# A change to a kernel

A Trainium2 kernel in Tile. Each change is traced through the code before it is run; then its result is given, and at the end why.

## The inputs

From the reference program:

~~~python
D_MODEL = 1024
BATCH = 1
SEQ = 512
DEPTH = 2
D_FF = 2816
EPS = 1e-6
N_EVEN = (DEPTH + 1) // 2
N_ODD = DEPTH // 2
GLA_HEADS = 4
GLA_VAL = D_MODEL // 2
GLA_DV = GLA_VAL // GLA_HEADS
GLA_DK = GLA_DV // 2
GLA_KEY = GLA_HEADS * GLA_DK
GLA_GATE_RANK = 16
GLA_TAU = 16.0
GLA_CHUNK = 64
POOL_WINDOWS = (2, 4, 8, 16)
POOL_GROUPS = 4
POOL_WIDTH = D_MODEL // 2
POOL_GDIM = POOL_WIDTH // POOL_GROUPS
IN0_WIDTH = 2 * GLA_KEY + 2 * GLA_VAL + GLA_GATE_RANK + POOL_WIDTH
NSA_HDIM = 64
NSA_HEADS = D_MODEL // NSA_HDIM
NSA_KV_GROUPS = 2
NSA_HPG = NSA_HEADS // NSA_KV_GROUPS
NSA_KV = NSA_KV_GROUPS * NSA_HDIM
CMP_BLOCK = 32
CMP_STRIDE = 16
CMP_HIDDEN = 256
SLC_BLOCK = 64
SLC_TOP = 16
WINDOW = 512
Q_BLOCK = 128
IN1_WIDTH = NSA_HEADS * NSA_HDIM + 6 * NSA_KV + 3 * NSA_HEADS
NEG = -1e30
FORCE = 1e4
kernel_name = "hybrid_gla_pool_nsa_macaron"
_first_inputs = setup_inputs
~~~

The reference program's inputs, by name, type and shape:

~~~text
x: float32 [1, 512, 1024]
norm_ffn1: float32 [2, 1024]
ffn1_wg: float32 [2, 1024, 2816]
ffn1_wu: float32 [2, 1024, 2816]
ffn1_wd: float32 [2, 2816, 1024]
norm_mix: float32 [2, 1024]
norm_ffn2: float32 [2, 1024]
ffn2_wg: float32 [2, 1024, 2816]
ffn2_wu: float32 [2, 1024, 2816]
ffn2_wd: float32 [2, 2816, 1024]
a_w_in: float32 [1, 1024, 2064]
a_gate_w2: float32 [1, 16, 256]
a_gate_b: float32 [1, 256]
a_gla_norm: float32 [1, 128]
a_pool_w: float32 [1, 4, 128, 128]
a_pool_scale: float32 [1, 512]
a_w_out: float32 [1, 1024, 1024]
c_w_in: float32 [1, 1024, 1840]
c_cmp_pe: float32 [1, 32, 64]
c_cmpk_w1: float32 [1, 2048, 256]
c_cmpk_w2: float32 [1, 256, 64]
c_cmpv_w1: float32 [1, 2048, 256]
c_cmpv_w2: float32 [1, 256, 64]
c_w_out: float32 [1, 1024, 1024]
final_norm: float32 [1024]
~~~

## The kernel

This version passes the check below. Parts that the changes do not touch are left out, as marked.

~~~python
from contextlib import ExitStack
import concourse.bass as bass
import concourse.tile as tile
from concourse import mybir
F32 = mybir.dt.float32
F32R = mybir.dt.float32r
BF = mybir.dt.bfloat16
U32 = mybir.dt.uint32
AF = mybir.ActivationFunctionType
OP = mybir.AluOpType
AX = mybir.AxisListType
PSUM = bass.MemoryType.PSUM
T = 512
D = 1024
F = 2816
KB = D // 128
FB = F // 128
PARTS = (8, 7, 7)
EPS = 1e-6
C_GATEB, C_GLAN, C_POOLS, C_VANY, C_ROWM, C_PE, C_W2, C_RC = 56, 58, 59, 63, 64, 66, 82, 338
N_VEC = 402
NRAW = 3
VPART = (0, 3, 6, 8)
def unit_shapes():
    out = []
    def ffn(j):
        f0 = 0
        for p, n in enumerate(PARTS):
            for f in range(f0, f0 + n):
                out.append((("g", j, f), 1024, True))
                out.append((("u", j, f), 1024, True))
            for d in range(KB):
                out.append((("d", j, p, d), n * 128, True))
            f0 += n
# ... lines 35 to 61 left out
def build(tc, a, stages=None):
    nc = tc.nc
    ctx = ExitStack()
    with ctx:
        _build(ctx, tc, nc, a, stages)
def _build(ctx, tc, nc, a, stages):
    if stages is None:
        stages = ("f0", "m0", "f1", "f2", "m1", "f3", "fin")
    pool = lambda name, bufs=1, **kw: tc.tile_pool(name=name, bufs=bufs, **kw)
    cst = ctx.enter_context(pool("cst"))
    res = ctx.enter_context(pool("res"))
    xp = ctx.enter_context(pool("xp", 8))
    wp = ctx.enter_context(pool("wp", 3))
    npl = ctx.enter_context(pool("npl", 1))
    ctx.enter_context(tc.manual_schedule())
    V, S, P, TE = nc.vector, nc.scalar, nc.gpsimd, nc.tensor
    f32 = lambda ap: ap.bitcast(F32)
    h = []
    for k in range(KB):
        t = res.tile([128, T], F32, name=f"h{k}")
        h.append(t)
    vec = cst.tile([128, N_VEC], F32, name="vec")
    ident = cst.tile([128, 128], F32, name="ident")
    ones = cst.tile([128, 128], F32, name="ones")
    mhalf = cst.tile([128, 4], F32, name="mhalf")
    V.memset(ones, 1.0)
    zero = cst.tile([128, 64], F32, name="zero")
    V.memset(zero, 0.0)
    V.memset(mhalf, -0.5)
    ones_r = cst.tile([128, 128], F32R, name="ones_r")
    V.tensor_copy(ones_r, ones)
    warm = cst.tile([1, 1], F32, name="warm")
    S.activation(warm, ones[0:1, 0:1], AF.Silu)
    units = [u for u in unit_shapes()]
    def used(key):
        if key[0] in ("g", "u", "d"):
            return f"f{key[1]}" in stages
        if key[0] in ("kc", "vc", "ks", "kw", "vsw", "w1", "qq", "co"):
            return "m1" in stages
        return "m0" in stages
    offs, off = [], 0
    for key, n, sp in units:
# ... lines 104 to 106 left out
    class Stream:
        def __init__(self):
            self.i = self.nd = self.ncv = 0
            self.pool_lo = False
            self.raw, self.hi, self.lo = {}, {}, {}
        def dma_parts(self, parts):
            key, n, sp = units[sel[0]]
            t = wp.tile([128, 1024], F32, name="wr", bufs=NRAW)
            src = bass.AP(tensor=a["wts"].tensor, offset=a["wts"].offset + offs[sel[0]], ap=[[n, 128], [1, n]])
            self.raw[0] = t
            self.nd = 1
            for c in range(parts):
                c = slice(n * c // parts, n * (c + 1) // parts)
                nc.sync.dma_start(t[:, c], src[:, c])
                yield
        def dma(self, upto):
            while self.nd < min(upto, len(sel)):
                j = self.nd
                if j >= NRAW:
                    o = j - NRAW
                    if o >= (self.ncv if units[sel[o]][2] else self.i):
                        return
                key, n, sp = units[sel[j]]
                t = wp.tile([128, 1024], F32, name="wr", bufs=NRAW)
                src = bass.AP(tensor=a["wts"].tensor, offset=a["wts"].offset + offs[sel[j]],
                              ap=[[n, 128], [1, n]])
                nc.sync.dma_start(t[:, :n], src)
                self.raw[j] = t
                self.nd += 1
        def half(self, c0, w=512):
            j = self.ncv
            if j >= len(sel):
                return
            key, n, sp = units[sel[j]]
            if c0 + w >= 1024:
                self.ncv += 1
            if sp and c0 < n:
                if c0 == 0:
                    self.hi[j] = wp.tile([128, 1024], F32R, name="wh")
                    self.lo[j] = wp.tile([128, 1024], F32R, name="wl")
                hi, lo, c = self.hi[j], self.lo[j], slice(c0, min(c0 + w, n))
                if key[0] == "gr":
                    q = hi[:, 0:384].rearrange("p (a b) -> p a b", b=48)
                    r = self.raw[j][:, 0:128].rearrange("p (a b) -> p a b", b=16)
                    S.activation(q[:, :, 0:16], r, AF.Copy)
                    S.activation(q[:, :, 16:32], zero[:, None, 0:16].to_broadcast([128, 8, 16]), AF.Copy)
                    V.tensor_sub(q[:, :, 32:48], r, f32(q[:, :, 0:16]))
                    return
                S.activation(hi[:, c], self.raw[j][:, c], AF.Copy)
                if self.pool_lo:
                    P.tensor_tensor(lo[:, c], self.raw[j][:, c], f32(hi[:, c]), op=OP.subtract)
                else:
                    V.tensor_sub(lo[:, c], self.raw[j][:, c], f32(hi[:, c]))
        def conv(self, upto):
            while self.ncv < min(upto, len(sel)):
                self.half(0)
                self.half(512)
        def next(self, *key):
            j = self.i
            assert units[sel[j]][0] == key, (units[sel[j]][0], key)
            self.i += 1
            self.dma(j + 1)
            self.conv(j + 1)
            return self.hi.pop(j, None), self.lo.pop(j, None), self.raw.pop(j)
        def pump(self, ahead=2):
            self.dma(self.i + ahead)
            self.conv(self.i + ahead)
            self.dma(self.i + 5)
    W = Stream()
    class Norm:
        def __init__(self, gi):
            self.gi = gi
            self.xh, self.xl = [None] * KB, [None] * KB
            self.ssum = npl.tile([128, T], F32, name="ssum")
            self.n = 0
        def split(self, k):
            g = vec[:, self.gi * 8 + k:self.gi * 8 + k + 1]
            xh = xp.tile([128, T], F32R, name="xh")
            xl = xp.tile([128, T], F32R, name="xl")
            S.activation(xh, h[k], AF.Copy, scale=g)
            V.scalar_tensor_tensor(xl, h[k], g, f32(xh), op0=OP.mult, op1=OP.subtract)
            self.xh[k], self.xl[k] = xh, xl
        def square(self, k, eng=P):
            if self.n == 0:
                S.activation(self.ssum, h[k], AF.Square)
            else:
                sq = npl.tile([128, T], F32, name="sq", bufs=2)
                S.activation(sq, h[k], AF.Square)
                eng.tensor_tensor(self.ssum, self.ssum, sq, op=OP.add)
            self.n += 1
        def add(self, k):
            self.split(k)
            self.square(k)
        def add_final(self, k, c):
            g = vec[:, self.gi * 8 + k:self.gi * 8 + k + 1]
            if k < KB - 1:
                self.square(k)
                S.activation(h[k], h[k], AF.Copy, scale=g)
                return
            if c.start == 0:
                self.last = npl.tile([128, T], F32, name="sq", bufs=2)
                self.hg = npl.tile([128, T], F32, name="rstd")
            S.activation(self.last[:, c], h[k][:, c], AF.Square)
            if c.stop == T:
                V.tensor_scalar(self.hg, h[k], g, None, op0=OP.mult)
        def finish1(self, ps):
            self.rcol = rms_cols(self.ssum, 1.0 / D, ps)
            self.dg = rms_diag(self.rcol)
        def finish2(self, ps):
            self.rstd = rms_rows(self.dg, ps, npl, "rstd", 1)
            return self.rstd
    def rms_cols(ssum, scale, ps):
        for i in range(4):
            TE.matmul(ps[:, i:i + 1], ssum[:, i * 128:(i + 1) * 128], ones[:, 0:1], start=True, stop=True)
        var = npl.tile([128, 4], F32, name="var", bufs=2)
        V.tensor_scalar(var, ps[:, 0:4], scale, EPS, op0=OP.mult, op1=OP.add)
        rc = npl.tile([128, 4], F32, name="rc", bufs=2)
        P.tensor_tensor(rc, var, mhalf, op=OP.pow)
        return rc
    def rms_diag(rc):
        hi = npl.tile([128, T], F32R, name="dgh")
        lo = npl.tile([128, T], F32R, name="dgl")
        dg = npl.tile([128, T], F32, name="sq", bufs=2)
        for i in range(4):
            V.tensor_scalar(dg[:, i * 128:(i + 1) * 128], ident, rc[:, i:i + 1], None, op0=OP.mult)
        S.activation(hi, dg, AF.Copy)
        V.tensor_sub(lo, dg, f32(hi))
        return hi, lo
    def rms_rows(dg, ps, pool_, name, bufs):
        TE.matmul(ps, ones_r, dg[0], start=True, stop=False)
        TE.matmul(ps, ones_r, dg[1], start=False, stop=True)
        t = pool_.tile([128, T], F32, name=name, bufs=bufs)
        S.activation(t, ps, AF.Copy)
        return t
    def mm3(out, wh, wl, xh, xl, first, last):
        TE.matmul(out, wh, xh, start=first, stop=False)
        TE.matmul(out, wh, xl, start=False, stop=False)
        TE.matmul(out, wl, xh, start=False, stop=last)
    def proj(out, w, nm, ncol=128, mid=None):
        hi, lo, _ = w
        for k in range(KB):
            if k == 6 and mid:
                mid()
            mm3(out, hi[:, k * ncol:(k + 1) * ncol], lo[:, k * ncol:(k + 1) * ncol],
                nm.xh[k], nm.xl[k], k == 0, k == KB - 1)
    def ffn(j, nm, nxt, split=True, first=False):
        with ExitStack() as c:
# ... lines 254 to 257 left out
            for p, n in enumerate(PARTS):
                ah, al = [], []
                wait = []
                def gate(pg):
                    t1 = wk.tile([128, T], F32, name="t1")
                    V.tensor_mul(t1, pg, nm.rstd)
                    sg = wk.tile([128, T], F32, name="sg")
                    S.activation(sg, t1, AF.Silu)
                    return sg
                def act(pu, sg):
                    t2 = wk.tile([128, T], F32, name="t2")
                    V.tensor_mul(t2, pu, nm.rstd)
                    av = wk.tile([128, T], F32, name="av")
                    V.tensor_mul(av, sg, t2)
                    ahi = ap_.tile([128, T], F32R, name="ahi")
                    alo = ap_.tile([128, T], F32R, name="alo")
                    S.activation(ahi, av, AF.Copy)
                    V.tensor_sub(alo, av, f32(ahi))
                    ah.append(ahi)
                    al.append(alo)
                def norm(step):
                    pn = ps.tile([128, T], F32, name="pn", bufs=1)
                    if step:
                        nm.finish2(pn)
                    else:
                        nm.finish1(pn)
                f1 = 1 if first else 0
                for f in range(f0, f0 + n):
                    pg = ps.tile([128, T], F32, name="pg")
# ... lines 287 to 291 left out
                    pu = ps.tile([128, T], F32, name="pu")
                    proj(pu, W.next("u", j, f), nm, mid=(lambda: norm(1)) if f == f1 else None)
                    wait.append((pg, pu, sg))
                    if f < f1:
# ... lines 296 to 298 left out
                        continue
                    for n_, (g_, u_, s_) in enumerate(wait):
                        s_ = s_ or gate(g_)
                        if n_ == 0:
# ... lines 303 to 306 left out
                for d in range(KB):
                    pd = ps.tile([128, T], F32, name="pd")
# ... lines 309 to 320 left out
    def mixer0(nm, nxt):
        with ExitStack() as c:
# ... lines 323 to 326 left out
            cmask = sb.tile([128, 128], F32, name="cmask")
            nc.sync.dma_start(cmask, a["gmask"])
            gw2 = sb.tile([48, 256], F32, name="gw2")
            nc.sync.dma_start(gw2, a["gw2"])
            one_c = sb.tile([128, 1], F32, name="one_c")
            V.memset(one_c, 1.0)
            smask = se.tile([128, T], F32, name="smask")
# ... lines 334 to 336 left out
            for i in range(4):
                t = sb.tile([128, T], F32, name=f"attT{i}")
                P.memset(t, 0.0)
                attT.append(t)
            def pj():
                return ps.tile([128, T], F32, name="pj", bufs=2)
            def at():
                return ps.tile([128, T], F32, name="at", bufs=2)
            pgr = ps.tile([128, T], F32, name="po", bufs=3)
# ... lines 346 to 357 left out
            grT = se.tile([48, T], F32, name="grT")
            V.tensor_mul(grT, pgr[0:48, :], rstd[0:48, :])
            kT, qT = [], []
            def evac(name, p, scale=None):
                t = se.tile([128, T], F32, name=name)
                if scale is None:
                    V.tensor_mul(t, p, rstd)
                else:
                    V.scalar_tensor_tensor(t, p, scale, rstd, op0=OP.mult, op1=OP.mult)
                return t
# ... lines 368 to 375 left out
            for b in range(2):
                pz = at()
                TE.matmul(pz, gw2[:, b * 128:(b + 1) * 128], grT, start=True, stop=True)
                z = sb.tile([128, T], F32, name="w", bufs=5)
                S.activation(z, pz, AF.Identity, bias=vec[:, C_GATEB + b:C_GATEB + b + 1])
                na = sb.tile([128, T], F32, name="w", bufs=5)
# ... lines 382 to 384 left out
            for b in range(2):
# ... lines 386 to 388 left out
                bt = se.tile([128, T], F32, name=f"bT{b}")
# ... lines 390 to 399 left out
            for b in range(2):
                e = sb.tile([128, T], F32, name="w", bufs=5)
                S.activation(e, bT[b], AF.Exp, scale=1.0 / 16)
                qd = sb.tile([128, T], F32, name=f"qd{b}")
                V.tensor_mul(qd, qT[b], e)
                e2 = sb.tile([128, T], F32, name="w", bufs=5)
                S.activation(e2, bT[b], AF.Exp, scale=-1.0 / 16)
                ki = sb.tile([128, T], F32, name=f"ki{b}")
                V.tensor_mul(ki, kT[b], e2)
                bv = bT[b].rearrange("p (c t) -> p c t", t=64)
                df = sb.tile([128, T], F32, name="w", bufs=5)
# ... lines 411 to 413 left out
                ke = se.tile([128, T], F32, name=f"ke{b}")
                V.tensor_mul(ke, kT[b], df)
                dc = sb.tile([128, 8], F32, name=f"dc{b}")
# ... lines 417 to 421 left out
            def att(hd):
                b, r = divmod(hd, 2)
                p = at()
                for tb in range(4):
                    s = slice(tb * 128, (tb + 1) * 128)
                    TE.matmul(p[:, s], kinv[b][r * 64:(r + 1) * 64, s], qdec[b][r * 64:(r + 1) * 64, s],
                              start=True, stop=True)
                V.copy_predicated(attT[hd].rearrange("p (c t) -> p c t", t=128),
                                  cmask.bitcast(U32)[:, None, :].to_broadcast([128, 4, 128]),
                                  p.rearrange("p (c t) -> p c t", t=128))
            vt = []
            pv = [ps.tile([128, T], F32, name="po", bufs=3) for _ in range(3)] + [pj()]
# ... lines 434 to 445 left out
            for tb in range(4):
                t = sb.tile([128, T], F32, name=f"vt{tb}")
# ... lines 448 to 450 left out
            def kend_t():
                for b in range(2):
                    p = at()
                    for tb in range(4):
                        TE.transpose(p[:, tb * 128:(tb + 1) * 128], kend[b][:, tb * 128:(tb + 1) * 128], ident)
                    t = sb.tile([128, T], F32, name=f"kt{b}")
                    S.activation(t, p, AF.Copy)
                    ketok.append(t)
# ... lines 459 to 461 left out
            pwr = sb.tile([128, 512], F32, name="w", bufs=5)
            nc.sync.dma_start(pwr, a["poolw"])
            pwh = sl.tile([128, 512], F32R, name="pwh")
            pwl = sl.tile([128, 512], F32R, name="pwl")
# ... lines 466 to 468 left out
            for i in range(2):
                t = sl.tile([128, 16 + T], F32, name=f"pp{i}")
                P.memset(t[:, :16], 0.0)
                pp.append(t)
            wsum = [sl.tile([128, 16 + T], F32, name=f"wsum{i}") for i in range(4)]
# ... lines 474 to 476 left out
            def gproj(i):
                p = pj()
                proj(p, W.next("gg", i), nm)
                t = sb.tile([128, T], F32, name="w", bufs=5)
                V.tensor_mul(t, p, rstd)
                sg[i] = sl.tile([128, T], F32, name="sg", bufs=2)
                S.activation(sg[i], t, AF.Silu)
                W.pump()
            mh, ml = [None] * KB, [None] * KB
            win = {}
            def pproj(i):
                p = pj()
                proj(p, W.next("p", i), nm)
                x = pp[i % 2]
                V.tensor_mul(x[:, 16:], p, rstd)
                src, step = x, 1
                for q in range(i + 1):
                    dst = wsum[2 + i % 2] if q == i else wsum[q % 2]
                    P.tensor_tensor(dst[:, 16:], src[:, 16:], src[:, 16 - step:16 - step + T], op=OP.add)
                    src, step = dst, step * 2
                win[i] = (x, src)
                W.pump()
            def pmean(i):
                x, src = win[i]
                t = sb.tile([128, T], F32, name="w", bufs=5)
                V.scalar_tensor_tensor(t, src[:, 16:], 1.0 / (2 << i), x[:, 16:], op0=OP.mult, op1=OP.subtract)
                t2 = sb.tile([128, 16], F32, name="pd2", bufs=2)
                V.tensor_mul(t2, src[:, 16:32], vec[:, C_RC + 16 * i:C_RC + 16 * i + 16])
                V.tensor_sub(t[:, :16], t2, x[:, 16:32])
                ph = sl.tile([128, T], F32R, name="ph")
                pl = sl.tile([128, T], F32R, name="pl")
                S.activation(ph, t, AF.Copy)
                V.tensor_sub(pl, t, f32(ph))
                win[i] = (ph, pl)
            def pmat(i):
                ph, pl = win[i]
                hi, lo = pwh, pwl
                po = pj()
                mm3(po, hi[:, i * 128:(i + 1) * 128], lo[:, i * 128:(i + 1) * 128], ph, pl, True, True)
                sc = vec[:, C_POOLS + i:C_POOLS + i + 1]
                mh[4 + i] = sl.tile([128, T], F32R, name=f"mh{4 + i}")
                ml[4 + i] = sl.tile([128, T], F32R, name=f"ml{4 + i}")
                S.activation(mh[4 + i], po, AF.Copy, scale=sc)
                V.scalar_tensor_tensor(ml[4 + i], po, sc, f32(mh[4 + i]), op0=OP.mult, op1=OP.subtract)
            st = []
            def states(b):
                s = sb.tile([128, 7, 128], F32, name=f"S{b}")
# ... lines 524 to 540 left out
            def o_head(hd):
                b, r = divmod(hd, 2)
                p = ps.tile([128, T], F32, name="po", bufs=3)
# ... lines 544 to 551 left out
                sq = sl.tile([128, T], F32, name="osq")
                S.activation(sq, p, AF.Square)
                og[hd] = (p, sq)
            def o_sum(hd):
                og[hd] += (rms_cols(og[hd][1], 1.0 / 128, at()),)
            def o_diag(hd):
                og[hd] += (rms_diag(og[hd][2]),)
            def o_norm(hd):
                r_ = rms_rows(og[hd][3], ps.tile([128, T], F32, name="pn", bufs=1), sb, "w", 5)
                V.tensor_mul(attT[hd], og[hd][0], r_)
            def o_gate(*hds):
                for hd in hds:
                    t = attT[hd]
                    V.scalar_tensor_tensor(t, t, vec[:, C_GLAN:C_GLAN + 1], sg[hd], op0=OP.mult, op1=OP.mult)
                    mh[hd] = sl.tile([128, T], F32R, name=f"mh{hd}")
                    ml[hd] = sl.tile([128, T], F32R, name=f"ml{hd}")
                    S.activation(mh[hd], t, AF.Copy)
                for hd in hds:
                    V.tensor_sub(ml[hd], attT[hd], f32(mh[hd]))
# ... lines 571 to 606 left out
            o_gate(3)
            def out(d, pd, w, ks_):
                hi, lo, _ = w
                for k in ks_:
                    mm3(pd, hi[:, k * 128:(k + 1) * 128], lo[:, k * 128:(k + 1) * 128], mh[k], ml[k], k == 7, k == 3)
            pds = [(pj(), W.next("ao", 0))]
            out(0, *pds[0], (7, 6, 5, 4, 0, 1, 2))
            W.pump()
            pds.append((pj(), W.next("ao", 1)))
            out(1, *pds[1], (7, 6, 5, 4, 0, 1, 2))
            for d in range(KB):
                if d < 2:
                    pd = pds[d][0]
                    out(d, *pds[d], (3,))
                else:
                    pd = pj()
                    out(d, pd, W.next("ao", d), (7, 6, 5, 4, 0, 1, 2, 3))
                V.tensor_add(h[d], pd, h[d])
                nxt.add(d)
                if d:
                    W.pump()
    def mixer1(nm, nxt):
        with ExitStack() as c:
            sb = c.enter_context(pool("m1s", 1, reuse_waits="tile"))
            kA, kB, VS, V3, KC, VC = {}, {}, {}, {}, {}, {}
            kcr, vcr = {}, {}
            gts = sb.tile([128, 4, 16, 3], F32, name="gts")
            identb = sb.tile([128, 128], BF, name="identb")
            V.tensor_copy(identb, ident)
            negb = sb.tile([128, 128], BF, name="negb")
            VSa = sb.tile([128, 4, 4, 192], F32R, name="VS")
            S.activation(VSa[:, :, :, 128:192].rearrange("p a b c -> p (a b) c"),
                         zero[:, None, :].to_broadcast([128, 16, 64]), AF.Copy)
            V3a = sb.tile([128, 4, 128], F32, name="V3")
            P.memset(V3a[:, :, 64:128], 0.0)
            for br in range(2):
                for g in range(2):
                    kA[br, g] = sb.tile([128, T], F32R, name=f"kA{br}{g}")
                    kB[br, g] = sb.tile([68, T], F32R, name=f"kB{br}{g}")
                    P.dma_start(kB[br, g][64:68, :], a["keyrows"])
                    VS[br, g], V3[br, g] = VSa[:, 2 * br + g], V3a[:, 2 * br + g]
            for g in range(2):
                KC[g] = sb.tile([128, 2, 32], F32, name=f"KC{g}")
                P.memset(KC[g], 0.0)
                for hh in range(2):
                    VC[g, hh] = sb.tile([128, 128], F32R, name=f"VC{g}{hh}")
            op_ = c.enter_context(pool("m1o", 1, reuse_waits="tile"))
            o = [op_.tile([128, T], F32, name=f"o{m}") for m in range(KB)]
            aq = c.enter_context(pool("m1u", 1, reuse_waits="tile"))
            qst, bias, qp = {}, {}, {}
            def qload(m):
                t = aq.tile([128, 4, 2, 32], F32, name="cb", bufs=2)
                nc.sync.dma_start(t, a["cbias"][m])
                bias[m] = t
                qb = []
                for hh in range(2):
                    b_ = aq.tile([68, T], F32R, name="qB", bufs=4)
                    P.dma_start(b_[64:68, :], a["qrows"][2 * m + hh])
                    qb.append(b_)
                qst[m] = [None, None, qb]
            def qproj(m, k, bank=None):
                if k == 0:
                    qp[m] = (bank or ps.tile([128, T], F32, name="X"), W.next("qq", m))
                p, (hi, lo, _) = qp[m]
                mm3(p, hi[:, k * 128:(k + 1) * 128], lo[:, k * 128:(k + 1) * 128], nm.xh[k], nm.xl[k],
                    k == 0, k == KB - 1)
            def qevac(m, step):
                if step == 0:
                    qf = aq.tile([128, T], F32, name="qf", bufs=2)
                    V.scalar_tensor_tensor(qf, qp.pop(m)[0], 0.125, nm.rstd, op0=OP.mult, op1=OP.mult)
                    qst[m][0], qst[m][1] = qf, []
                    return
                hh, step = divmod(step - 1, 3)
                r, r2 = slice(hh * 64, hh * 64 + 64), slice(64 - hh * 64, 128 - hh * 64)
                if step == 0:
                    qst[m][1].append(aq.tile([128, T], F32R, name="qA", bufs=3))
                    S.activation(qst[m][1][hh][r, :], qst[m][0][r, :], AF.Copy)
                    return
                t = qst[m][1][hh]
# ... lines 686 to 689 left out
                else:
                    S.activation(qst[m][2][hh][0:64, :], f32(t[r, :]), AF.Copy)
            pvs = {}
            def values(tb, part, bank=None):
                if part == 0:
                    pvs[tb] = bank or ps.tile([128, T], F32, name="O", bufs=2)
                p = pvs[tb]
                hi, lo, _ = vsw[part]
                for k in range(VPART[part], VPART[part + 1]):
                    c = slice((k - VPART[part]) * 304, (k - VPART[part] + 1) * 304)
                    xh, xl = nm.xh[k][:, tb * 128:(tb + 1) * 128], nm.xl[k][:, tb * 128:(tb + 1) * 128]
                    mm3(p[:, 0:304], xh, xl, hi[:, c], lo[:, c], k == 0, k == KB - 1)
            def values_out(tb):
                p, rc = pvs.pop(tb), rcol[:, tb:tb + 1]
                src = p[:, 0:256].rearrange("p (a b) -> p a b", b=64)
                S.activation(VSa[:, :, tb, 64:128], src, AF.Copy, scale=rc)
                S.activation(gts[:, tb].rearrange("p b c -> p (b c)"), p[:, 256:304], AF.Tanh,
                             scale=rhalf[:, tb:tb + 1])
                if tb == 3:
                    S.activation(V3a[:, :, 0:64], src, AF.Copy, scale=rc)
                V.scalar_tensor_tensor(VSa[:, :, tb, 0:64], src, rc, f32(VSa[:, :, tb, 64:128]),
                                       op0=OP.mult, op1=OP.subtract)
            with ExitStack() as c2:
                s2 = c2.enter_context(pool("m1t", 1, reuse_waits="tile"))
                ps = c2.enter_context(pool("m1p", 2, space=PSUM, reuse_waits="tile"))
                neg = s2.tile([128, 128], F32, name="neg")
                nc.sync.dma_start(neg, a["neg"])
                R, Z = {}, {}
                def pj():
                    return ps.tile([128, T], F32, name="pj", bufs=4)
                def pn():
                    return ps.tile([128, T], F32, name="pn", bufs=2)
                def relay(nmx, p):
                    r = s2.tile([128, 2, 32, 8], F32, name="R" + nmx)
                    for par in range(2):
                        for g in range(2):
                            view = lambda x: x[g * 64:(g + 1) * 64, :].rearrange(
                                "p (n r two) -> p n r two", r=8, two=2)[:, :, :, par]
                            V.tensor_mul(r[par * 64:(par + 1) * 64, g], view(p), view(rstd))
                    R[nmx] = r
                def windows(nmx):
                    z = s2.tile([128, 16, 2, 31], F32, name="Z" + nmx)
                    for s in range(2):
                        V.tensor_add(z[:, 8 * s:8 * s + 8],
                                     R[nmx][:, :, s:s + 31, :].rearrange("p g n r -> p r g n"),
                                     vec[:, C_PE + 8 * s:C_PE + 8 * s + 8][:, :, None, None]
                                     .to_broadcast([128, 8, 2, 31]))
                    Z[nmx] = z
                pn0 = pn()
                pkc = pj()
                proj(pkc, W.next("kc"), nm)
                nm.finish1(pn0)
                W.pump()
                pvc = pj()
                proj(pvc, W.next("vc"), nm)
                rstd = nm.finish2(pn())
                rcol = nm.rcol
                rhalf = s2.tile([128, 4], F32, name="rhalf")
# ... lines 748 to 750 left out
                V.tensor_copy(negb, neg)
                W.pump()
                relay("v", pvc)
                windows("v")
                def keys(br, key):
                    p = pj()
                    proj(p, W.next(key), nm)
                    W.pump(3)
                    kf = s2.tile([128, T], F32, name="kf", bufs=2)
                    V.tensor_mul(kf, p, rstd)
                    k2 = s2.tile([64, T], F32, name="k2", bufs=2)
# ... lines 762 to 768 left out
                def hidden(wi, nmx, i0):
                    if i0 == 0:
                        hbank[wi] = pn()
                    ph = hbank[wi]
                    for i in range(i0, i0 + 2):
                        _, _, raw = W.next("w1", wi, i)
                        for q in range(4):
                            kt = 4 * i + q
                            TE.matmul(ph[0:62, 0:256], Z[nmx][:, kt].rearrange("p a b -> p (a b)"),
                                      raw[:, q * 256:(q + 1) * 256], start=kt == 0, stop=kt == 15)
                        W.pump()
                def gelu(wi):
                    ph = hbank[wi]
                    x = s2.tile([62, 256], F32, name="gx", bufs=2)
                    V.tensor_copy(x, ph[0:62, 0:256])
                    u = aq.tile([62, 256], F32, name="gu", bufs=2)
                    V.tensor_mul(u, x, x)
                    V.tensor_scalar(u, u, 0.044715, 1.0, op0=OP.mult, op1=OP.add)
                    V.tensor_mul(u, u, x)
                    S.activation(u, u, AF.Tanh, scale=0.7978845608028654)
                    V.tensor_scalar(u, u, 1.0, 0.5, op0=OP.add, op1=OP.mult)
                    V.tensor_mul(u, u, x)
                    hid.append(u)
# ... lines 792 to 797 left out
                for k in range(KB):
                    qproj(0, k, bank)
                W.pump()
                gelu(0)
                for e in range(4):
# ... lines 803 to 805 left out
                for part in range(3):
                    vsw.append(W.next("vsw", part))
                    for tb in (3, 2, 1, 0) if part else range(4):
                        if part == 0:
# ... lines 810 to 814 left out
                    if part < 2:
                        W.pump()
                    if part == 0:
                        hidden(1, "v", 2)
                        for e in range(4, 7):
                            qevac(0, e)
                        gelu(1)
                V.tensor_scalar(gts, gts, 0.5, 0.5, op0=OP.mult, op1=OP.add)
                V.tensor_scalar(gts[:, 0, :, 0], gts[:, 0, :, 0], vec[:, C_VANY:C_VANY + 1], None, op0=OP.mult)
                warm = s2.tile([1, 1], F32, name="warm")
                S.activation(warm, zero[0:1, 0:1], AF.Exp)
            hk = aq.tile([128, 2, 64], F32, name="hk")
            hv = aq.tile([128, 2, 2, 4, 32], F32, name="hv")
            P.memset(hv, 0.0)
            def cmp_weights(i):
                pk = ps.tile([128, T], F32, name="T", bufs=2)
# ... lines 831 to 843 left out
                if i == 0:
# ... lines 845 to 850 left out
                    for g in range(2):
                        S.activation(KC[g][64:128, 1, 0:31], pk[0:64, g * 31:(g + 1) * 31], AF.Copy)
                    return
                g = i - 1
# ... lines 855 to 859 left out
                for hh in range(2):
                    S.activation(VC[g, hh][:, 0:64], pk[:, 0:64], AF.Copy, scale=rm[hh])
                for hh in range(2):
                    V.scalar_tensor_tensor(VC[g, hh][:, 64:128], pk[:, 0:64], rm[hh], f32(VC[g, hh][:, 0:64]),
# ... lines 864 to 867 left out
            OFF = (0, 128, 384, 768)
            JX = ((0, 1), (2,), (3,))
            Pt, St, Sb, PT, ob = {}, {}, {}, {}, {}
            def scores(u, x):
                m, hh, br = u
                g = m // 4
                qa, qb = qst[m][1][hh], qst[m][2][hh]
                bk = ps.tile([128, T], F32, name="S", bufs=3)
                def half(w, keys, start, stop):
                    for j in JX[x]:
                        c0 = 256 if j == 1 else 0
                        n = max(256, 128 * (j + 1))
                        TE.matmul(bk[:, c0:c0 + n], w[:, j * 128:(j + 1) * 128], keys[:, 0:n],
                                  start=start and j != 1, stop=stop, skip_group_check=True)
                        Sb[u, j] = bk[:, c0:c0 + (j + 1) * 128]
                half(qa, kA[br, g], True, False)
                if x == 0:
                    d_ = bk.rearrange("p (a b) -> p a b", b=128)[:, 0:4:3, :]
                    TE.matmul(d_, identb, negb[:, None, :].to_broadcast([128, 2, 128]), start=False, stop=False,
                              skip_group_check=True)
                else:
                    j = JX[x][0]
                    TE.matmul(bk[:, j * 128:(j + 1) * 128], identb, negb, start=False, stop=False,
                              skip_group_check=True)
                half(qb, kB[br, g], False, True)
            def rowmax(u, x):
                if x == 0:
                    St[u] = at_.tile([128, 16], F32, name="st", bufs=3)
                    Pt[u] = at_.tile([128, 1280], F32, name="P", bufs=3)
                for j in JX[x]:
                    V.tensor_reduce(St[u][:, j:j + 1], Sb[u, j], axis=AX.X, op=OP.max, negate=True)
            def exps(u, x):
                st = St[u]
                for j in JX[x]:
                    S.activation(Pt[u][:, OFF[j]:OFF[j] + 128 * (j + 1)], Sb.pop((u, j)), AF.Exp,
                                 bias=st[:, j:j + 1], accum_out=st[:, 4 + j:5 + j])
            def weigh(u):
                m, hh, br = u
                st, pt = St.pop(u), Pt[u]
                V.reciprocal(st[:, 8:12], st[:, 4:8])
                V.tensor_mul(st[:, 12:16], st[:, 8:12], gts[:, :, 2 * m + hh, 1 + br])
                for j in range(4):
                    x = pt[:, OFF[j]:OFF[j] + 128 * (j + 1)]
                    P.tensor_scalar(x, x, st[:, 12 + j:13 + j], 1.0, op0=OP.mult, op1=OP.mult)
            KX = ((0,), (1, 3), (2,))
            def transposes(u, x):
                pt = Pt[u]
                bk = ps.tile([128, T], F32, name="T", bufs=2)
                c0 = 0
                for kb in KX[x]:
                    for j in range(kb, 4):
                        TE.transpose(bk[:, c0:c0 + 128], pt[:, OFF[j] + kb * 128:OFF[j] + (kb + 1) * 128], ident)
                        c0 += 128
                PT[u, x] = bk
                if x == 2:
                    del Pt[u]
            def his(u, x):
                bk = PT[u, x]
                n = (512, 384, 256)[x]
                hi = at_.tile([128, n], F32R, name=f"PTh{x}")
                lo = at_.tile([128, n], F32R, name=f"PTl{x}")
                S.activation(hi, bk[:, 0:n], AF.Copy)
                p3 = None
                if x == 1:
                    p3 = at_.tile([128, 128], F32, name="PT3")
                    S.activation(p3, bk[:, 384:512], AF.Copy)
                PT[u, x] = (hi, lo, p3, bk[:, 0:n])
            def lows(u, x):
                hi, lo, _, src = PT[u, x]
                V.tensor_sub(lo, src, f32(hi))
            def pv(u, x):
                m, hh, br = u
                g = m // 4
                hi, lo, p3, _ = PT.pop((u, x))
                if br == 0 and x == 0:
                    ob[m, hh] = ps.tile([128, T], F32, name="O", bufs=2)
                bk = ob[m, hh]
                vs = VS[br, g]
                kb = (0, 1, 2)[x]
                q0 = kb * 128
                TE.matmul(bk[:, q0:512], vs[:, kb, 0:128], hi, start=(br == 0 and kb == 0), stop=False,
                          skip_group_check=True)
                TE.matmul(bk[:, q0:512], vs[:, kb, 64:192], lo, start=False, stop=False, skip_group_check=True)
                if x == 1:
                    TE.matmul(bk[:, 384:512], V3[br, g], p3, start=False, stop=False, skip_group_check=True)
            cm = {}
            def cmp_step(m, step):
                if step == 0:
                    p = ps.tile([128, T], F32, name="S", bufs=3)
                    for j in range(4):
                        TE.matmul(p[:, j * 64:(j + 1) * 64], qst[m][0][:, j * 128:(j + 1) * 128],
                                  KC[m // 4].rearrange("p a b -> p (a b)"), start=True, stop=True)
                    e = at_.tile([128, 8, 32], F32, name="ce", bufs=2)
                    st = at_.tile([128, 3, 8], F32, name="cst", bufs=2)
                    cm[m] = (e, st)
                    V.tensor_add(e, p[:, 0:256].rearrange("p (a b) -> p a b", b=32),
                                 bias[m].rearrange("p a h b -> p (a h) b"))
                elif step == 1:
                    e, st = cm[m]
                    V.tensor_reduce(st[:, 0], e, axis=AX.X, op=OP.max)
                    V.tensor_sub(e, e, st[:, 0][:, :, None].to_broadcast([128, 8, 32]))
                    S.activation(e, e, AF.Exp)
                elif step == 2:
                    e, st = cm[m]
                    V.tensor_reduce(st[:, 1], e, axis=AX.X, op=OP.add)
                    V.reciprocal(st[:, 2], st[:, 1])
                    V.tensor_mul(st[:, 1].rearrange("p (a b) -> p a b", b=2),
                                 st[:, 2].rearrange("p (a b) -> p a b", b=2), gts[:, :, 2 * m:2 * m + 2, 0])
                    P.tensor_tensor(e, e, st[:, 1][:, :, None].to_broadcast([128, 8, 32]), op=OP.mult)
                elif step == 3:
                    e, st = cm[m]
                    p = ps.tile([128, T], F32, name="S", bufs=3)
                    for j in range(4):
                        TE.transpose(p[0:64, j * 128:(j + 1) * 128],
                                     e[:, 2 * j:2 * j + 2].rearrange("p a b -> p (a b)"), ident)
                    cm[m] = p
                else:
                    p = cm[m]
                    t = at_.tile([128, T], F32R, name="PC")
                    S.activation(t[0:64, :], p[0:64, :], AF.Copy)
                    V.tensor_sub(t[64:128, :], p[0:64, :], f32(t[0:64, :]))
                    cm[m] = t
            oq = {}
            def out_head(m, hh, step):
                bk = ob[m, hh]
                if step == 0:
                    TE.matmul(bk, VC[m // 4, hh], cm[m], start=False, stop=True, skip_group_check=True)
                elif step == 1:
                    oq[m, hh] = at_.tile([64, T], F32, name="ox")
                    S.activation(oq[m, hh], bk[64:128, :], AF.Copy)
                else:
                    V.tensor_add(o[m][hh * 64:(hh + 1) * 64, :], bk[0:64, :], oq[m, hh])
            U = [(m, hh, br) for m in range(KB) for hh in range(2) for br in range(2)]
            NU = len(U)
            W.pool_lo = True
            at_t = lambda t: (U[t // 3], t % 3) if 0 <= t < 3 * NU else None
            QEV = ({8: 0, 9: 1, 10: 2, 12: 3, 14: 4, 16: 6, 17: 5}, {11: 0, 12: 1, 13: 2, 14: 3, 16: 4, 17: 6, 18: 5})
            CMP = {5: 0, 6: 1, 8: 2, 11: 3, 12: 4}
            for t in range(-3, 3 * NU + 11):
                m1, k2 = divmod(t + 3, 12)
                m1 += 1
                if at_t(t):
# ... lines 1010 to 1042 left out
                        cmp_step(m - d, CMP[k3 + 12 * d])
                if at_t(t - 1) and at_t(t - 1)[1] == 2:
                    weigh(at_t(t - 1)[0])
                if 0 <= m < KB - 1:
                    if k3 == (4 if m else 6):
                        W.dma(W.i + 2)
                        W.half(0)
                    if k3 == (7 if m else 8):
                        W.half(512)
                        W.dma(W.i + 5)
            W.pool_lo = False
            W.pump()
            att_.close()
            sp = c.enter_context(pool("m1x", 1, reuse_waits="tile"))
            oh, ol = [], []
            for m in range(KB):
                a_ = sp.tile([128, T], F32R, name=f"oh{m}")
                b_ = sp.tile([128, T], F32R, name=f"ol{m}")
                S.activation(a_, o[m], AF.Copy)
                V.tensor_sub(b_, o[m], f32(a_))
                oh.append(a_)
                ol.append(b_)
            for d in range(KB):
                pd = ps.tile([128, T], F32, name="T", bufs=2)
                hi, lo, _ = W.next("co", d)
                for k in range(KB):
                    mm3(pd, hi[:, k * 128:(k + 1) * 128], lo[:, k * 128:(k + 1) * 128], oh[k], ol[k],
                        k == 0, k == KB - 1)
                V.tensor_add(h[d], pd, h[d])
                nxt.add(d)
                W.pump()
    gains = {"f0": 0, "f1": 4, "m0": 2, "m1": 3, "f2": 1, "f3": 5, "fin": 6}
    nc.sync.dma_start(vec[:, 0:56], a["vec"][:, 0:56])
    first = W.dma_parts(4)
    for k in range(KB):
        nc.sync.dma_start(h[k], a["xt"][k])
        if k % 2 == 0:
            next(first, None)
    next(first, None)
    nc.gpsimd.dma_start(ident, a["ident"])
    nc.gpsimd.dma_start(vec[:, 56:N_VEC], a["vec"][:, 56:N_VEC])
    W.dma(3)
    nm = Norm(gains[stages[0]])
    for k in range(KB):
        if stages[0] != "fin":
            nm.split(k)
        if k % 2 == 0:
            W.half(128 * k, 256)
    W.pump()
    for k in range(4 if stages[0][0] == "f" else KB):
        nm.square(k, V)
    for i, s in enumerate(stages):
        if s == "fin":
            with ExitStack() as c:
                ps = c.enter_context(pool("zp", 8, space=PSUM, reuse_waits="tile"))
                ob_ = c.enter_context(pool("zo", 1, reuse_waits="tile"))
                bank = [ps.tile([128, T], F32, name="o") for _ in range(8)]
                bank[1], bank[6] = bank[6], bank[1]
                p = bank[7]
                def sums(x, first):
                    for tb in range(4):
                        TE.matmul(p[:, tb:tb + 1], x[:, tb * 128:(tb + 1) * 128], ones[:, 0:1],
                                  start=first and tb == 0, stop=not first, skip_group_check=True)
                def trans(k, tbs=range(4)):
                    for tb in tbs:
                        c0 = k % 4 * 128
                        TE.transpose(bank[tb + k // 4 * 4][:, c0:c0 + 128], h[k][:, tb * 128:(tb + 1) * 128], ident)
# ... lines 1110 to 1112 left out
                trans(1)
                sums(nm.last, False)
                for k in range(2, 4):
                    trans(k)
                var = npl.tile([128, 4], F32, name="var", bufs=2)
                V.tensor_scalar(var, p[:, 0:4], 1.0 / D, EPS, op0=OP.mult, op1=OP.add)
                rc = npl.tile([128, 4], F32, name="rc", bufs=2)
                P.tensor_tensor(rc, var, mhalf, op=OP.pow)
# ... lines 1121 to 1124 left out
                for n in range(8):
                    t = ob_.tile([128, T], F32, name=f"ot{n}")
                    for c0, c1 in ((0, 256), (256, T)) if n == 0 else ((0, T),):
                        if n % 2:
                            V.tensor_scalar(t[:, c0:c1], bank[n][:, c0:c1], rc[:, n % 4:n % 4 + 1], None, op0=OP.mult)
                        else:
                            S.activation(t[:, c0:c1], bank[n][:, c0:c1], AF.Copy, scale=rc[:, n % 4:n % 4 + 1])
                        (nc.scalar if n % 2 else nc.sync).dma_start(
                            a["out"][n % 4 * 128:(n % 4 + 1) * 128, n // 4 * 512 + c0:n // 4 * 512 + c1], t[:, c0:c1])
            break
        last = i == len(stages) - 1
        nxt = Norm(gains[stages[i + 1]] if not last else 0)
        sp = last or stages[i + 1] != "fin"
        if s[0] == "f":
            ffn(int(s[1]), nm, nxt, sp, i == 0)
        elif s == "m0":
            mixer0(nm, nxt)
        else:
            mixer1(nm, nxt)
        nm = nxt
        if last:
            out = a["out"].rearrange("(k a) d -> k (a d)", k=KB).rearrange("k (p t) -> k p t", t=T)
            for k in range(KB):
                nc.sync.dma_start(out[k], h[k])
def layout(i):
    import numpy as np
    A = lambda n: np.asarray(i[n])
# ... lines 1152 to 1155 left out
    ffw = [(A(f"ffn{1 + (j % 2)}_wg")[j // 2], A(f"ffn{1 + (j % 2)}_wu")[j // 2], A(f"ffn{1 + (j % 2)}_wd")[j // 2])
           for j in range(4)]
    fs = [sum(PARTS[:p]) for p in range(len(PARTS))]
    wout, cout = A("a_w_out")[0], A("c_w_out")[0]
    w1 = [A("c_cmpk_w1")[0], A("c_cmpv_w1")[0]]
    for key, n, sp in unit_shapes():
        t = key[0]
        if t in ("g", "u"):
# ... lines 1164 to 1216 left out
    slopes = np.array([2.0 ** (-8.0 * (k + 1) / 16) for k in range(16)], dtype=f).reshape(8, 2).T.reshape(16)
    def split(v):
        b = v.astype(f).view(np.uint32)
        hi = (b & np.uint32(0xFFFFF000)).view(f)
        return hi, v.astype(f) - hi
    qrows = np.zeros((16, 4, T), f)
    for n in range(16):
        hi, lo = split(-slopes[n] * t.astype(f))
# ... lines 1225 to 1240 left out
def kernel(**inputs):
# ... lines 1242 to 1246 left out
    for name, v in layout(inputs).items():
        v = np.ascontiguousarray(v)
        arrays[f"in_{name}_dram"] = v
        args[name] = nc.dram_tensor(f"in_{name}_dram", v.shape, mybir.dt.from_np(v.dtype), kind="ExternalInput").ap()
    args["out"] = nc.dram_tensor("out_0_dram", (T, D), F32, kind="ExternalOutput").ap()
# ... lines 1252 to 1257 left out
~~~

## The check

Each version is built for the chip and then run in the instruction-level simulator with its race detector on. The run must end, and the outputs must be finite and agree with the reference within bounds. A version can fail by a data race, a semaphore race, a deadlock, NaN or inf, wrong values, a read of memory that it has not written, or a refusal by the build. The simulator fills memory that was never written with NaN and refuses most reads of bytes that still belong to an earlier tile. Tile gives a tile its slot at its first write; tiles of one tag take their slots in the order in which the code first writes them, while other ready work may be reordered; a deadlock over slots is found when the kernel is built. The race detector takes semaphore waits and drains, with what follows from them, as order. Queue order serves between TensorE's matmuls and transposes, except in the row-tile case below; on another engine it does not order a compute instruction's write after an earlier compute instruction's read, whatever the distance. It also counts as data races, when nothing orders them, two engines on one PSUM bank and 32-partition quadrant, reads included; two matmuls from different row tiles of one tiling mode into one bank and quadrant; and two Pool instructions in which different Q7 cores both read or both write the same 16 partitions, the cores being counted from each operand's start partition. A wait on an engine's compute instruction covers its earlier compute instructions. Most reads of SBUF or PSUM bytes last written under another tensor's name are refused, padding included.

## Change 1, to the kernel above

~~~diff
--- before.py
+++ after.py
@@ -660,7 +660,7 @@
                 bias[m] = t
                 qb = []
                 for hh in range(2):
-                    b_ = aq.tile([68, T], F32R, name="qB", bufs=4)
+                    b_ = aq.tile([128, T], F32R, name="qB", bufs=4)
                     P.dma_start(b_[64:68, :], a["qrows"][2 * m + hh])
                     qb.append(b_)
                 qst[m] = [None, None, qb]
@@ -889,7 +889,7 @@
                     j = JX[x][0]
                     TE.matmul(bk[:, j * 128:(j + 1) * 128], identb, negb, start=False, stop=False,
                               skip_group_check=True)
-                half(qb, kB[br, g], False, True)
+                half(qb[0:68, :], kB[br, g], False, True)
             def rowmax(u, x):
                 if x == 0:
                     St[u] = at_.tile([128, 16], F32, name="st", bufs=3)
@@ -1003,6 +1003,27 @@
             at_t = lambda t: (U[t // 3], t % 3) if 0 <= t < 3 * NU else None
             QEV = ({8: 0, 9: 1, 10: 2, 12: 3, 14: 4, 16: 6, 17: 5}, {11: 0, 12: 1, 13: 2, 14: 3, 16: 4, 17: 6, 18: 5})
             CMP = {5: 0, 6: 1, 8: 2, 11: 3, 12: 4}
+            oh, ol, pds = {}, {}, {}
+            def osplit(m, pool_, tags):
+                oh[m], ol[m] = (pool_.tile([128, T], F32R, name=n_, bufs=b_) for n_, b_ in tags)
+                S.activation(oh[m], o[m], AF.Copy)
+                V.tensor_sub(ol[m], o[m], f32(oh[m]))
+            def oproj(d, k0, k1):
+                if d not in pds:
+                    pds[d] = (ps.tile([128, T], F32, name="T" if d > 2 else "S" if d else "X",
+                                      bufs=2 if d > 2 else 3 if d else 1), W.next("co", d))
+                pd, (hi, lo, _) = pds[d]
+                for k in range(k0, k1):
+                    mm3(pd, hi[:, k * 128:(k + 1) * 128], lo[:, k * 128:(k + 1) * 128], oh[k], ol[k],
+                        k == 0, k == KB - 1)
+            FILL = [(78 + 3 * m, osplit, m, xp, (("xh", 8), ("xl", 8))) for m in range(4)]
+            FILL += [(92, osplit, 4, aq, (("qA", 3), ("qB", 4))), (95, osplit, 5, aq, (("qA", 3), ("qB", 4))),
+                     (98, osplit, 6, aq, (("qA", 3), ("qB", 4)))]
+            FILL += [(80, W.half, 0), (83, W.half, 512), (86, W.half, 0), (89, W.half, 512)]
+            FILL += [(88 + 2 * k, oproj, 0, k, k + 1) for k in range(4)]
+            FILL += [(97 + k, oproj, 0, 4 + k, 5 + k) for k in range(3)]
+            FILL += [(97 + k, oproj, 1, 2 * k, 2 * k + 2) for k in range(3)] + [(100, oproj, 1, 6, 7)]
+            FILL += [(101 + k, oproj, 2, 2 * k, 2 * k + 2) for k in range(3)] + [(104, oproj, 2, 6, 7)]
             for t in range(-3, 3 * NU + 11):
                 m1, k2 = divmod(t + 3, 12)
                 m1 += 1
@@ -1043,6 +1064,9 @@
                         cmp_step(m - d, CMP[k3 + 12 * d])
                 if at_t(t - 1) and at_t(t - 1)[1] == 2:
                     weigh(at_t(t - 1)[0])
+                for st_ in range(len(FILL)):
+                    if FILL[st_][0] == t:
+                        FILL[st_][1](*FILL[st_][2:])
                 if 0 <= m < KB - 1:
                     if k3 == (4 if m else 6):
                         W.dma(W.i + 2)
@@ -1054,23 +1078,16 @@
             W.pump()
             att_.close()
             sp = c.enter_context(pool("m1x", 1, reuse_waits="tile"))
-            oh, ol = [], []
-            for m in range(KB):
-                a_ = sp.tile([128, T], F32R, name=f"oh{m}")
-                b_ = sp.tile([128, T], F32R, name=f"ol{m}")
-                S.activation(a_, o[m], AF.Copy)
-                V.tensor_sub(b_, o[m], f32(a_))
-                oh.append(a_)
-                ol.append(b_)
+            osplit(KB - 1, sp, (("oh", 1), ("ol", 1)))
             for d in range(KB):
-                pd = ps.tile([128, T], F32, name="T", bufs=2)
-                hi, lo, _ = W.next("co", d)
-                for k in range(KB):
-                    mm3(pd, hi[:, k * 128:(k + 1) * 128], lo[:, k * 128:(k + 1) * 128], oh[k], ol[k],
-                        k == 0, k == KB - 1)
-                V.tensor_add(h[d], pd, h[d])
-                nxt.add(d)
+                oproj(d, 0 if d > 2 else KB - 1, KB)
+                V.tensor_add(h[d], pds.pop(d)[0], h[d])
+                if d < 4:
+                    nxt.split(d)
+                nxt.square(d)
                 W.pump()
+            for d in range(4, KB):
+                nxt.split(d)
     gains = {"f0": 0, "f1": 4, "m0": 2, "m1": 3, "f2": 1, "f3": 5, "fin": 6}
     nc.sync.dma_start(vec[:, 0:56], a["vec"][:, 0:56])
     first = W.dma_parts(4)
~~~

### Trace

1. The hunks, in the diff's order.
   - `qB` in `aq` goes from [68, T] to [128, T], F32R, 4 slots.
   - `scores` slices `qb[0:68, :]` for the second `half`.
   - `osplit`, `oproj` and a `FILL` table are added. They touch tags `xh`/`xl` (xp, 8), `qA` (3), `qB` (4), PSUM tags `X`, `S` (3), `T` (2), and, through `W.half` and `W.next`, tags `wh`/`wl`.
   - The main loop runs `FILL` entries by `t`.
   - The tail drops sixteen `oh`/`ol` tiles for one pair in `m1x`, finishes `pds`, splits `nxt` 0 to 3 in the loop and 4 to 7 after it.

2. `qB`. Each partition row is still 512 × 4 = 2048 bytes, so space per partition does not grow. Do rows 68 to 127 get read unwritten? `half(qb[0:68, :], ...)` reads 68 rows. `P.dma_start(b_[64:68, :], ...)` writes 64 to 67 and the qevac copy writes `[0:64, :]`. `kB` has 68 rows, so the contraction matches. The extra rows are read only after `osplit` writes all 128.

3. `xh`/`xl` slots. nm holds eight of each. `osplit(0..3)` at t = 78, 81, 84, 87 takes the slots of nm.xh[0..3]. Their last reader is `qproj(7, k)`; its calls lie in left-out lines. `m1` is 7 for t = 69 to 80, and QEV puts `qevac(7, 0)` at key 8, which reads as t = 77. A spread over that window puts k = 0 before 78. The printed lines fit; the exact step is unseen.

4. `qA`/`qB` slots. Sixteen tiles of each come from m = 0 to 7. The seventeenth `qA` (t = 92) follows tile 13, which is (6, 1), last scored at t = 83. At t = 95 it is (7, 0), scored to 89; at t = 98, (7, 1), scored to 95. For `qB` the tiles replaced are (6, 0), (6, 1), (7, 0). All have their readers earlier in the code.

5. Is `o[m]` complete when split? The loop ends at t = 106, and the work has period 12 in m, so head 7 ends at most at 106, head 6 at 94 and head 5 at 82. `osplit(6)` is at 98, `osplit(5)` at 95. Splits precede uses: oh[3] at 87 against `oproj(0, 3, 4)` at 94; oh[4] at 92 against 97; oh[6] at 98 against 99.

6. PSUM. `X` is last used by qproj(7), evacuated about t = 77, and `pds[0]` starts at 88. `S` for `pds[1]` at 97 and `pds[2]` at 101 come after the last scores (95) and after `cmp_step(7, 3)` (84 + 11 = 95). Three groups stay open, each in its own bank, so one group's first matmul cannot clear another's written bits; the Trainium skill's PSUM page gives that clearing as the 2 KiB bank on the written quadrants. Accumulation runs k = 0 to 6 in the loop and k = 7 after it, with start only at k = 0 and stop only at 7.

7. Weight stream before the tail. The m = 6 pair of halves (t = 76 and 79) most plausibly converts co 0; `FILL` adds co 1 (80, 83) and co 2 (86, 89). With that count, `W.dma(W.i + 5)` at t = 79 fetches raw up to co 3, since o = j - 3 must be below `ncv`. In any case `W.next("co", 0)`, `1` and `2` at t = 88, 97, 101 force these three to be converted.

8. How many `wh` slots stay taken? `wp = ctx.enter_context(pool("wp", 3))` and `wp.tile([128, 1024], F32R, name="wh")` give three. co 0, co 1 and co 2 are each read again by `oproj(d, KB - 1, KB)` after the loop, so all three slots are live at the loop's end. The same holds for `wl`.

9. What allocates next? After the loop stands the unchanged `W.pool_lo = False` and `W.pump()`. `W.i` is now at co 3, because three `next` calls moved it on. `pump` runs `self.conv(self.i + 2)`, hence `half(0)` of co 3: a new `wh` and `wl`, the `wh` first written by `S.activation(hi[:, c], ...)` on ScalarE. In the old code the pump at this place stood at co 0, with no later co weight held back by a half-done projection.

10. Can that slot come free? It needs the last read of co 0, `oproj(0, 7, 8)`. That reads oh[7] and ol[7], made by `osplit(KB - 1, sp, ...)`, whose `S.activation(oh[m], o[m], AF.Copy)` is a ScalarE instruction written after the pump. The Trainium skill's PSUM page calls the ScalarE queue strict FIFO. So ScalarE stands at the co 3 conversion, waiting for TensorE; TensorE waits for oh[7]; oh[7] is behind the conversion on ScalarE. The cycle closes.

11. Could the scheduler lift `osplit(7)` over the conversion? Ready work may be reordered in general, and oh[7] depends on no `wh` slot. But the kernel enters `tc.manual_schedule()`, whose name points to the written order being kept. That is the one way out, and the printed lines do not show it open.

12. The rest of the tail. `nxt.split(0..3)` takes the slots of nm.xh[4..7], and 4 to 7 take those of oh[0..3] after `oproj(7)`, so no cycle arises there. `square` runs in order 0 to 7, so `ssum` is complete. The `T` banks for d > 2 alternate over two slots, each drained by `V.tensor_add`. `m1x` shrinks. Names `ps` and `sp` are bound when called.

13. Weighing. Data, banks and values close. The retained `W.pump()` asks for a fourth `wh` tile while three are held for work that ScalarE reaches only afterwards. With written order kept, this is met on every run, and a slot deadlock is found when the kernel is built. The forecast is a deadlock; the remaining doubt is reordering under the manual schedule and the unseen qproj steps.

Verdict before the run: it deadlocks (chance of passing: 22 in 100).

### Result

The version deadlocked.

~~~text
DeadlockException: Deadlock detected!
Tile wr_12606 (needed by I-12607, InstDMACopy from kernel.py::133) is waiting for a slot of tag 'wr' (without tag= or offset=, a tile's tag is its name) of pool 'wp' (bufs=3); all of that tag's slots are held by wr_12001, wr_12590, wr_12604.
Tile wh_12592 (needed by I-12594, InstActivation from kernel.py::155) is waiting for a slot of tag 'wh' (without tag= or offset=, a tile's tag is its name) of pool 'wp' (bufs=3); all of that tag's slots are held by wh_11910, wh_12027, wh_12187.
If the tiles on a line above must be live at the same time, raise bufs= for their tag or give some of them another tag.
  line 1269, in kernel: with tile.TileContext(nc) as tc:
~~~

## Trying a fix

Steps 8 to 10 found this fault. I-12594, in the pump left after the loop, needs wh_12592 for co 3; wh_11910, wh_12027 and wh_12187 belong to co 0 to 2. The wr_12606 line follows: its slot waits for that stalled conversion. The pump must follow the three closing projections.

~~~diff
--- before.py
+++ after.py
@@ -1076,10 +1076,13 @@
                         W.dma(W.i + 5)
             W.pool_lo = False
-            W.pump()
             att_.close()
             sp = c.enter_context(pool("m1x", 1, reuse_waits="tile"))
             osplit(KB - 1, sp, (("oh", 1), ("ol", 1)))
+            for d in range(3):
+                oproj(d, KB - 1, KB)
+            W.pump()
             for d in range(KB):
-                oproj(d, 0 if d > 2 else KB - 1, KB)
+                if d > 2:
+                    oproj(d, 0, KB)
                 V.tensor_add(h[d], pds.pop(d)[0], h[d])
                 if d < 4:
~~~

The head 7 split and the last reads of co 0, 1 and 2 now precede the pump, so its two conversions find three freed pairs. Later pumps convert one weight each, after the projection that frees its slot. Three finished sums stay in X and two S banks, while later sums use T. The remaining risk is a hidden fault in the reused xh, qA or qB slots; the message names none of them. Chance of passing: 84 in 100.

The patched version passed the check.

The patched version passed; it was not run on a chip. The patch cures the fault and keeps every early projection. Two wordings are too strong. "must follow the three closing projections": the pump converts two weights, so two freed slots suffice, and what breaks the cycle is that head 7's split now comes first on ScalarE and VectorE. The closing projections are TensorE work and the pump has none, so moving it past them changes no engine's own order. "Later pumps convert one weight each": those at d = 0, 1 and 2 convert none, with `ncv` already at co 5. Nothing that could have run is given up: with all three slots held, co 3 could not be converted ahead of head 7's split.

## Why change 1 failed

The deciding rule is that, where `tc.manual_schedule()` keeps the written order, a tile may not wait for a slot whose last reader needs an instruction written later on the waiting engine. It comes from the slot count `pool("wp", 3)`, the written order and the message. Before the change, each co weight was fully read by its own pass of the tail loop, so no half-done projection held a slot at this pump.

On a chip. The build stops while the instructions are being ordered, so no program exists and nothing reaches a chip.

The trace in hindsight. The forecast was right and the cause is the real one; steps 8 to 10 decided it. Three `next` calls put `W.i` at co 3, so `conv(self.i + 2)` covers co 3 and co 4, while step 9 names only the first. The trace left out the `wr` line that the message also reports. Step 3 rested on left-out `qproj` lines, step 7 on "most plausibly", and step 11 on the name `tc.manual_schedule()`. The result settles step 11: nothing lifted the split over the conversion. Steps 2 to 6 get support from the patched version, which keeps the lines they treat.

To carry over. When a change takes weights early and leaves their last reads for later, count the pool slots at each prefetch in between, and check whether the instruction that frees a slot depends on one written, on the same engine, after the one that needs it.
